# Regrouping the sample tokens of the HGRN2 head into four 32-partition strips for the per-sequence state update

A Trainium2 kernel in raw Bass, reviewed for correctness before it was run.

## The reference

~~~python
import math
import jax
import jax.numpy as jnp
from jax import lax
import numpy as np
D_MODEL = 2048
BATCH = 1
SEQ = 256
DEPTH = 1
DEC_BATCH = 8
DEC_SEQ = 8
PAST_LEN = 2048
PAGE_SIZE = 128
HG_HEADS = 8
HG_DK = 128
HG_DV = 128
HG_WIDTH = HG_HEADS * HG_DV
HG_CHUNK = 64
DA_HEADS = 8
DA_DH = 64
DA_DV = 2 * DA_DH
DA_WIDTH = DA_HEADS * DA_DV
N_BUCKETS = 32
REL_MAX_DISTANCE = 128
Q_BLOCK = 128
D_FF = ((8 * D_MODEL // 3 + 255) // 256) * 256
RMS_EPS = 1e-6
NEG_INF = -1e30
_IN_SIZES = (HG_HEADS * HG_DK, HG_HEADS * HG_DK, HG_WIDTH, HG_WIDTH,
             2 * DA_HEADS * DA_DH, 2 * DA_HEADS * DA_DH, DA_WIDTH, D_MODEL, D_MODEL)
IN_SPLIT_POINTS = tuple(int(s) for s in np.cumsum(_IN_SIZES)[:-1])
N_IN = int(sum(_IN_SIZES))
kernel_name = 'hgrn2_diffattn_gated_hybrid_step'
def rms_norm(x, w):
    xf = x.astype(jnp.float32)
    y = xf * lax.rsqrt(jnp.mean(xf * xf, axis=-1, keepdims=True) + RMS_EPS)
    return (y * w.astype(jnp.float32)).astype(x.dtype)
def t5_bucket(dist):
    n = jnp.maximum(dist, 0)
    max_exact = N_BUCKETS // 2
    nf = jnp.maximum(n, 1).astype(jnp.float32)
    large = max_exact + (jnp.log(nf / max_exact) / math.log(REL_MAX_DISTANCE / max_exact)
                         * (N_BUCKETS - max_exact)).astype(jnp.int32)
    large = jnp.minimum(large, N_BUCKETS - 1)
    return jnp.where(n < max_exact, n, large)
def diff_attend(q, k, v, q_pos, k_pos, bias_table, lam):
    b, lq = q.shape[:2]
    lk = k.shape[1]
    s = jnp.einsum('bqhd,bkhd->bhqk', q.astype(jnp.float32), k.astype(jnp.float32)) * (DA_DH ** -0.5)
    bucket = t5_bucket(q_pos[:, None] - k_pos[None, :])
    s = s + jnp.transpose(bias_table.astype(jnp.float32)[bucket], (2, 0, 1))[None]
    s = jnp.where((k_pos[None, :] <= q_pos[:, None])[None, None], s, NEG_INF)
    p = jax.nn.softmax(s, axis=-1).reshape(b, 2, DA_HEADS, lq, lk)
    pd = p[:, 0] - lam * p[:, 1]
    return jnp.einsum('bhqk,bkhv->bqhv', pd, v.astype(jnp.float32))
def attend_prompt(q, k, v, bias_table, lam):
    b, L = q.shape[:2]
    nb = L // Q_BLOCK
    pos = jnp.arange(L, dtype=jnp.int32)
    kf = k.astype(jnp.float32)
    vf = v.astype(jnp.float32)
    qb = jnp.moveaxis(q.reshape(b, nb, Q_BLOCK, 2 * DA_HEADS, DA_DH), 1, 0)
    pb = pos.reshape(nb, Q_BLOCK)
    o = lax.map(lambda a: diff_attend(a[0], kf, vf, a[1], pos, bias_table, lam), (qb, pb))
    return jnp.moveaxis(o, 0, 1).reshape(b, L, DA_HEADS, DA_DV)
def hgrn2_recurrence(q, f_logit, i, lb, s0):
    b, L, H, dk = q.shape
    dv = i.shape[-1]
    f = lb + (1.0 - lb) * jax.nn.sigmoid(f_logit.astype(jnp.float32))
    g = jnp.log(f)
    kin = 1.0 - f
    c = min(HG_CHUNK, L)
    pad = (-L) % c
    n = (L + pad) // c
    def blk(t):
        t = jnp.pad(t, ((0, 0), (0, pad), (0, 0), (0, 0)))
        return t.reshape(b, n, c, H, t.shape[-1]).transpose(0, 3, 1, 2, 4)
    qc = blk(q.astype(jnp.float32))
    kc = blk(kin)
    vc = blk(i.astype(jnp.float32))
    G = jnp.cumsum(blk(g), axis=3)
    qg = qc * jnp.exp(G)
    kg = kc * jnp.exp(-G)
    causal = jnp.tril(jnp.ones((c, c), dtype=bool))
    A = jnp.where(causal, jnp.einsum('bhncd,bhnsd->bhncs', qg, kg), 0.0)
    o_intra = jnp.einsum('bhncs,bhnsv->bhncv', A, vc)
    G_last = G[:, :, :, -1]
    dS = jnp.einsum('bhncd,bhncv->bhndv', kc * jnp.exp(G_last[:, :, :, None, :] - G), vc)
    decay = jnp.exp(G_last)
    def step(S, xs):
        d, ds = xs
        return d[..., None] * S + ds, S
    s_final, s_prev = lax.scan(step, s0.astype(jnp.float32),
                               (jnp.moveaxis(decay, 2, 0), jnp.moveaxis(dS, 2, 0)))
    o_inter = jnp.einsum('bhncd,nbhdv->bhncv', qg, s_prev)
    o = (o_intra + o_inter).transpose(0, 2, 3, 1, 4).reshape(b, n * c, H, dv)[:, :L]
    return o, s_final.astype(s0.dtype)
def decoder_layer(x, l, s0, past_k, past_v, params):
    (norm_mix_pre, norm_mix_post, norm_ffn_pre, norm_ffn_post, w_in, hg_lb_logits, hg_norm_w,
     lq1, lk1, lq2, lk2, da_subln_w, rel_bias_table, w_branch_hg, w_branch_da, w_out,
     w_ffn_up, w_ffn_down) = params
    b, L, _ = x.shape
    h = rms_norm(x, norm_mix_pre[l])
    u = h @ w_in[l]
    hq, hf, hi, hgate, dq, dk, dv, g_hg, g_da = jnp.split(u, IN_SPLIT_POINTS, axis=-1)
    lb = jnp.cumsum(jax.nn.softmax(hg_lb_logits.astype(jnp.float32), axis=0), axis=0)[l]
    lb = lb.reshape(HG_HEADS, HG_DK)
    o_hg, s_new = hgrn2_recurrence(hq.reshape(b, L, HG_HEADS, HG_DK), hf.reshape(b, L, HG_HEADS, HG_DK),
                                   hi.reshape(b, L, HG_HEADS, HG_DV), lb, s0)
    o_hg = rms_norm(o_hg.astype(x.dtype), hg_norm_w[l]) * jax.nn.silu(hgate.reshape(b, L, HG_HEADS, HG_DV))
    y_hg = o_hg.reshape(b, L, HG_WIDTH) @ w_branch_hg[l]
    q = dq.reshape(b, L, 2 * DA_HEADS, DA_DH)
    k = dk.reshape(b, L, 2 * DA_HEADS, DA_DH)
    v = dv.reshape(b, L, DA_HEADS, DA_DV)
    lam_init = 0.8 - 0.6 * math.exp(-0.3 * l)
    lam = (jnp.exp(jnp.sum(lq1[l].astype(jnp.float32) * lk1[l].astype(jnp.float32)))
           - jnp.exp(jnp.sum(lq2[l].astype(jnp.float32) * lk2[l].astype(jnp.float32))) + lam_init)
    if past_k is None:
        o_da = attend_prompt(q, k, v, rel_bias_table, lam)
    else:
        past_len = past_k.shape[1]
        k_all = jnp.concatenate([past_k, k.astype(past_k.dtype)], axis=1)
        v_all = jnp.concatenate([past_v, v.astype(past_v.dtype)], axis=1)
        q_pos = past_len + jnp.arange(L, dtype=jnp.int32)
        k_pos = jnp.arange(past_len + L, dtype=jnp.int32)
        o_da = diff_attend(q, k_all, v_all, q_pos, k_pos, rel_bias_table, lam)
    o_da = rms_norm(o_da.astype(x.dtype), da_subln_w[l]) * (1.0 - lam_init)
    y_da = o_da.reshape(b, L, DA_WIDTH) @ w_branch_da[l]
    mixed = (jax.nn.sigmoid(g_hg) * y_hg + jax.nn.sigmoid(g_da) * y_da) @ w_out[l]
    x = x + rms_norm(mixed, norm_mix_post[l])
    h = rms_norm(x, norm_ffn_pre[l])
    gate, up = jnp.split(h @ w_ffn_up[l], 2, axis=-1)
    ffn = (jax.nn.silu(gate) * up) @ w_ffn_down[l]
    x = x + rms_norm(ffn, norm_ffn_post[l])
    return x, k, v, s_new
def setup_inputs(seed: int = 0) -> dict:
    key = jax.random.key(seed)
    ks = jax.random.split(key, 26)
    n_pages = PAST_LEN // PAGE_SIZE
    n_used = DEC_BATCH * n_pages
    n_pool = n_used + max(1, n_used // 4)
    f32 = jnp.float32
    def nrm(k, shape, scale):
        return jax.random.normal(k, shape, f32) * scale
    def gain(k, shape):
        return 1.0 + 0.02 * jax.random.normal(k, shape, f32)
    page_table = jax.random.permutation(ks[5], n_pool)[:n_used].reshape(DEC_BATCH, n_pages).astype(jnp.int32)
    return {
        'x_prompt': nrm(ks[0], (BATCH, SEQ, D_MODEL), 1.0),
        'x_sample': nrm(ks[1], (DEC_BATCH, DEC_SEQ, D_MODEL), 1.0),
        'cache_k': nrm(ks[2], (DEPTH, n_pool, PAGE_SIZE, 2 * DA_HEADS, DA_DH), 1.0),
        'cache_v': nrm(ks[3], (DEPTH, n_pool, PAGE_SIZE, DA_HEADS, DA_DV), 1.0),
        'state_hgrn': nrm(ks[4], (DEPTH, DEC_BATCH, HG_HEADS, HG_DK, HG_DV), 0.5),
        'page_table': page_table,
        'norm_mix_pre': gain(ks[6], (DEPTH, D_MODEL)),
        'norm_mix_post': gain(ks[7], (DEPTH, D_MODEL)),
        'norm_ffn_pre': gain(ks[8], (DEPTH, D_MODEL)),
        'norm_ffn_post': gain(ks[9], (DEPTH, D_MODEL)),
        'w_in': nrm(ks[10], (DEPTH, D_MODEL, N_IN), D_MODEL ** -0.5),
        'hg_lb_logits': nrm(ks[11], (DEPTH + 1, HG_HEADS * HG_DK), 0.1),
        'hg_norm_w': gain(ks[12], (DEPTH, HG_DV)),
        'da_lambda_q1': nrm(ks[13], (DEPTH, DA_DH), 0.1),
        'da_lambda_k1': nrm(ks[14], (DEPTH, DA_DH), 0.1),
        'da_lambda_q2': nrm(ks[15], (DEPTH, DA_DH), 0.1),
        'da_lambda_k2': nrm(ks[16], (DEPTH, DA_DH), 0.1),
        'da_subln_w': gain(ks[17], (DEPTH, DA_DV)),
        'rel_bias_table': nrm(ks[18], (N_BUCKETS, 2 * DA_HEADS), 0.5),
        'w_branch_hg': nrm(ks[19], (DEPTH, HG_WIDTH, D_MODEL), HG_WIDTH ** -0.5),
        'w_branch_da': nrm(ks[20], (DEPTH, DA_WIDTH, D_MODEL), DA_WIDTH ** -0.5),
        'w_out': nrm(ks[21], (DEPTH, D_MODEL, D_MODEL), D_MODEL ** -0.5),
        'w_ffn_up': nrm(ks[22], (DEPTH, D_MODEL, 2 * D_FF), D_MODEL ** -0.5),
        'w_ffn_down': nrm(ks[23], (DEPTH, D_FF, D_MODEL), D_FF ** -0.5),
    }
def reference(x_prompt, x_sample, cache_k, cache_v, state_hgrn, page_table, norm_mix_pre, norm_mix_post,
              norm_ffn_pre, norm_ffn_post, w_in, hg_lb_logits, hg_norm_w, da_lambda_q1, da_lambda_k1,
              da_lambda_q2, da_lambda_k2, da_subln_w, rel_bias_table, w_branch_hg, w_branch_da, w_out,
              w_ffn_up, w_ffn_down):
    params = (norm_mix_pre, norm_mix_post, norm_ffn_pre, norm_ffn_post, w_in, hg_lb_logits, hg_norm_w,
              da_lambda_q1, da_lambda_k1, da_lambda_q2, da_lambda_k2, da_subln_w, rel_bias_table,
              w_branch_hg, w_branch_da, w_out, w_ffn_up, w_ffn_down)
    n_seq, n_pages = page_table.shape
    past_len = n_pages * cache_k.shape[2]
    y_p = x_prompt
    y_s = x_sample
    kp_l, vp_l, sp_l, ks_l, vs_l, ss_l = [], [], [], [], [], []
    for l in range(DEPTH):
        s0 = jnp.zeros((x_prompt.shape[0], HG_HEADS, HG_DK, HG_DV), state_hgrn.dtype)
        y_p, kp, vp, sp = decoder_layer(y_p, l, s0, None, None, params)
        past_k = cache_k[l][page_table].reshape(n_seq, past_len, 2 * DA_HEADS, DA_DH)
        past_v = cache_v[l][page_table].reshape(n_seq, past_len, DA_HEADS, DA_DV)
        y_s, ks_, vs_, ss_ = decoder_layer(y_s, l, state_hgrn[l], past_k, past_v, params)
        kp_l.append(kp)
        vp_l.append(vp)
        sp_l.append(sp)
        ks_l.append(ks_)
        vs_l.append(vs_)
        ss_l.append(ss_)
    return (y_p, y_s, jnp.stack(kp_l), jnp.stack(vp_l), jnp.stack(sp_l),
            jnp.stack(ks_l), jnp.stack(vs_l), jnp.stack(ss_l))
_drawn_inputs = setup_inputs
def setup_inputs(seed=0):
    import zlib
    import numpy as np
    out = dict(_drawn_inputs(seed))
    spreads = {}
    factors = {'norm_mix_post': 3.429,
     'norm_ffn_pre': 3.44,
     'norm_ffn_post': 4.814,
     'hg_norm_w': 6.201,
     'da_subln_w': 4.38}
    for name, (base, spread) in spreads.items():
        noise = np.random.default_rng([zlib.crc32(name.encode()), seed]).standard_normal(out[name].shape)
        drawn = base * np.exp(spread * noise) if base else spread * noise
        out[name] = jnp.asarray(drawn.astype(out[name].dtype))
    for name, factor in factors.items():
        out[name] = (out[name] * factor).astype(out[name].dtype)
    return out
~~~

## The kernel before

This version passed the check below.

Parts that the change does not touch are left out, as marked.

~~~python
from contextlib import ExitStack
import concourse.bass as bass
from concourse import mybir
ALU = mybir.AluOpType
ACT = mybir.ActivationFunctionType
AX_X = mybir.AxisListType.X
F32 = mybir.dt.float32
F32R = mybir.dt.float32r
I32 = mybir.dt.int32
P = 128
D_MODEL, D_FF = 2048, 5632
SEQ, NB, NQ = 256, 8, 8
T = SEQ + NB * NQ
HEADS, MAPS, DH, DV = 8, 16, 64, 128
PAGE, PAGES, POOL = 128, 16, 160
PAST = PAGE * PAGES
CHUNK, CHUNKS = 64, T // 64
N_U = 56
DQT, DKT, DVT, GATE = 0, 8, 16, 24
EPS = 1e-6
LAM_INIT = 0.2
SCALE = DH ** -0.5
KT = D_MODEL // P
FT_N = D_FF // P
RAW, HALVES = 8, 4
BIAS_L = 384
NEAR = P + NQ
QUAD = 4
SETS_IN, SETS_U, FIRST = 22, 6, 7
RING = 12
R_BRANCH = 8 * SETS_IN
R_OUT = R_BRANCH + 32
R_UP = R_OUT + 32
R_DOWN = R_UP + 16 * (D_FF // 512)
LAST = NB - 1
AHEAD = 3
# ... lines 37 to 49 left out
ROUND = (items("A", 0, 2) + items("K", 0, 4) + items("A", 2, 4) + items("K", 4, 8) + items("A", 4, 6)
         + items("K", 8, 12) + items("A", 6, 8) + items("K", 12, 16) + items("D", 0, 4) + items("V", 0, 8)
         + items("D", 4, 7) + items("V", 8, 16) + items("D", 7, 8))
PLACES = {item: i % RING for i, item in enumerate(ROUND)}
ROUND_SLOTS = dict(PLACES)
LAST_TAIL = [("V", 0, 0), ("V", 1, 1), ("D", 0, 5), ("D", 1, 6), ("V", 2, 2), ("V", 3, 3), ("V", 4, 4), ("V", 5, 7),
             ("V", 6, 8), ("V", 7, 9), ("D", 2, 10), ("V", 8, 11), ("D", 3, 5), ("V", 9, 6), ("V", 10, 0), ("V", 11, 1),
             ("V", 12, 2), ("V", 13, 3), ("V", 14, 7), ("V", 15, 8)]
LAST_SLOTS = {item: PLACES[item] for item in ROUND if item[0] in "AK"}
LAST_SLOTS.update({(kind, q): slot for kind, q, slot in LAST_TAIL})
IN_LAST = 4
RING_FIRST = Ring(ROUND_SLOTS, {j: (-1, "D", j) for j in range(RAW)})
RING_ROUND = Ring(ROUND_SLOTS, {j: (-1, *h[1:]) for j, h in RING_FIRST.held.items()})
RING_LAST = Ring(LAST_SLOTS, {j: (-1, *h[1:]) for j, h in RING_FIRST.held.items()})
TURNS = len(ROUND) // RING
USED = [FIRST if j < RAW else 0 for j in range(RING)]
MORE = [USED[j] + TURNS * LAST + RING_LAST.uses[j] - SETS_IN - (j < IN_LAST) for j in range(RAW)]
# ... lines 67 to 79 left out
def build(nc, xT, ck, cv, st, pt, w_in, w_hg, w_da, w_out, w_up, w_dn, nrm, hgw, lbl, lamv,
          table, c_ident, c_scan, c_causal, c_own, c_pick, c_hot, c_coef,
          y_T, k_T, v_T, h_p, h_s):
    with ExitStack() as ctx:
        def sb(name, shape, dt=F32, where=None):
            return (where or ctx).enter_context(nc.sbuf_tensor(name, shape, dt))
        def sem(name):
            return ctx.enter_context(nc.semaphore(name))
        uT = nc.dram_tensor("uT", (N_U, P, T), F32, kind="Internal").ap()
        bias_rows = nc.dram_tensor("bias_rows", (MAPS, P, BIAS_L), F32, kind="Internal").ap()
        v_rows = nc.dram_tensor("v_rows", (NB * NQ, HEADS, DV), F32, kind="Internal").ap()
        w_hi = [sb(f"w_hi{j}", [P, 1024], F32R) for j in range(HALVES)]
        w_lo = [sb(f"w_lo{j}", [P, 1024], F32R) for j in range(HALVES)]
        ident = sb("ident", [P, P])
        ones = sb("ones", [P, P])
        ones_r = sb("ones_r", [P, P], F32R)
# ... lines 96 to 102 left out
        lam_s = sb("lam_s", [P, 8])
        pages = sb("pages", [1, NB * PAGES], I32)
        o_all = sb("o_all", [P, KT, T])
        o_hg, o_da = o_all[:, 0:HEADS, :], o_all[:, HEADS:, :]
        stage = [sb(f"stage{j}", [P, 4, T]) for j in range(2)]
        ps = ctx.enter_context(nc.psum_tensor("ps", [P, 8, 512], F32))
        at_ring = ExitStack()
        raw_all = sb("raw", [P, RING, 1024], F32, at_ring)
        raw = [raw_all[:, j, :] for j in range(RING)]
        at_in = ExitStack()
        x_hi = sb("x_hi", [P, KT, T], F32R, at_in)
        x_lo = sb("x_lo", [P, KT, T], F32R, at_in)
        scan_keep = sb("scan_keep", [P, T], F32, at_in)
        rs_all = sb("rs_all", [P, T], F32, at_in)
        causal = sb("causal", [P, T], I32, at_in)
        own = sb("own", [CHUNK, NB // 2], F32, at_in)
        pick = sb("pick", [P, 32], F32, at_in)
        lb_t = sb("lb_t", [P, 8, HEADS], F32, at_in)
        lb, omlb = lb_t[:, 6, :], lb_t[:, 7, :]
        aT = sb("aT", [P, T], F32, at_in)
        at_x = ExitStack()
        x_sq = [sb(f"x_sq{j}", [P, 2, T], F32, at_x) for j in range(3)]
        x_raw = sb("x_raw", [P, KT, T], F32, at_x)
        v_all = sb("v_all", [NB * NQ, HEADS * DV], F32, at_x)
        x_sum = sb("x_sum", [P, T], F32, at_x)
        lam_in = sb("lam_in", [P, 4, DH], F32, at_x)
        lam_p = sb("lam_p", [P, 2, DH], F32, at_x)
        hot = sb("hot", [33, BIAS_L], F32, at_x)
        tab = sb("tab", [33, MAPS], F32, at_x)
        bias_vec = sb("bias_vec", [MAPS, BIAS_L], F32, at_x)
        at_x.close()
        at_r = ExitStack()
        mq, mk, mv = (sb(n, [P, T], F32, at_r) for n in ("mq", "mk", "mv"))
        s0 = sb("s0", [P, NB, DV], F32, at_r)
        mb = sb("mb", [P, 2, 2 * P], F32, at_r)
        q_rows = sb("q_rows", [P, HEADS, 32], F32, at_r)
        q_all = sb("q_all", [P, HEADS, NB * NQ], F32, at_r)
        k_all = sb("k_all", [P, HEADS, NB * NQ], F32, at_r)
        k_own = sb("k_own", [P, HEADS, NQ], F32, at_r)
        p_new = sb("p_new", [NQ, P], F32, at_r)
# ... lines 143 to 149 left out
        sm = sb("sm", [P, 4], F32, at_r)
        rc = sb("rc", [P, 4], F32, at_r)
        state = sb("state", [P, 4, DV], F32, at_r)
        s_all = sb("s_all", [P, PAST + NQ], F32, at_r)
        n_e = sb("n_e", [P, T], F32, at_r)
        at_h = ExitStack()
        kin = sb("kin", [P, T], F32, at_h)
        fg = sb("fg", [P, T], F32, at_h)
        lg = fg
        G = sb("G", [P, T], F32, at_h)
        eG = sb("eG", [P, T], F32, at_h)
        kg = sb("kg", [P, T], F32, at_h)
        kd = fg
        qg = sb("qg", [P, T], F32, at_h)
        v_tok = sb("v_tok", [P, 2, P], F32, at_h)
        i_tok = sb("i_tok", [P, 3, DV], F32, at_h)
        kd_tok = sb("kd_tok", [P, 3, P], F32, at_h)
        o_s0 = sb("o_s0", [P, 2, DV], F32, at_h)
        i_own = sb("i_own", [CHUNK, NB // 2, DV], F32, at_h)
        s_at = sb("s_at", [P, 2, 3 * P], F32, at_h)
        pd2 = sb("pd2", [P, 3 * P], F32, at_h)
        pd = sb("pd", [P, 3 * P], F32, at_h)
        pdt = pd2.rearrange("p (c k) -> p c k", c=3)
        at_h.close()
        at_mix = ExitStack()
        p_keys = sb("p_keys", [P, PAGES, P], F32, at_mix)
        v_new = sb("v_new", [NQ, HEADS * DV], F32, at_mix)
        o_rows = sb("o_rows", [P, 2 * DV], F32, at_mix)
        o_second = sb("o_second", [P, HEADS, NQ], F32, at_mix)
        n_sq = sb("n_sq", [P, T + SEQ], F32, at_mix)
        n_rs, n_rs2 = n_sq[:, 0:T], n_sq[:, T:]
        sq_hi = sb("sq_hi", [P, T + SEQ], F32R, at_mix)
        sq_lo = sb("sq_lo", [P, T + SEQ], F32R, at_mix)
        at_mix.close()
        at_r.close()
        at_in.close()
        at_ring.close()
        sb("raw_kept", [P, RAW, 1024])
# ... lines 188 to 191 left out
        sb("x_hi_kept", [P, KT, T], F32, at_branch)
        s_smp = sb("s_smp", [P, HEADS * NB * NQ], F32, at_branch)
        sb("below_m", [P, 1792], F32, at_branch)
        m_hi = sb("m_hi", [P, KT, T], F32R, at_branch)
# ... lines 196 to 234 left out
        HEAD_LOADS = 16 * 5
# ... lines 236 to 281 left out
        def w_granule(w, q, n):
            return w.rearrange("s q p n -> q s p n")[q][bass.ds(n, 1)].rearrange("a p n -> (a p) n")
        def load(sp, r, slot, src, first=False):
            if not first:
                sp.wait_ge(lo_ready, r - RAW + 1)
            sp.dma_start(raw[slot][:, :], src).then_inc(raw_landed[slot], 16)
        def split_hi(act, r, slot, use, first=False):
            act.wait_ge(raw_landed[slot], 16 * (use + MORE[slot]))
            if not first:
                act.wait_ge(granule_used, r - HALVES + 1)
            act.activation(w_hi[slot % HALVES][:, :], raw[slot][:, :], ACT.Copy).then_inc(hi_ready, 1)
        def split_lo(dve, r, slot, q=None):
            half = (slot if q is None else q) % HALVES
            dve.wait_ge(hi_ready, r + 1)
# ... lines 296 to 362 left out
        NT = [(0, P), (P, P), (2 * P, CHUNK)]
        ROOT_AT = [(0, 0), (1, 0), (0, 1)]
        def token_sums(pe, c, src, bank, at, **flags):
            b, col = ROOT_AT[c]
            for j in range(NT[c][1] // 32):
# ... lines 368 to 370 left out
            return ins
        def first_sums(pe, src, bank, at):
            for c in range(2):
                token_sums(pe, c, src, bank, at, start=True, stop=False)
        def last_sums(pe, src, last, bank, at):
            for c in range(2):
                token_sums(pe, c, last, bank, at, start=False, stop=True)
# ... lines 378 to 383 left out
        def spread_roots(pe, bank):
            for c, (t0, n) in enumerate(NT):
                ins = pe.matmul(ps[:, bank, t0:t0 + n], root[0:n, c:c + 1].broadcast_to([n, P]), ident[0:n, 0:n],
                                start=True, stop=True)
            return ins
# ... lines 389 to 396 left out
        CONSTS = 16 * 12
        def head_loads(pool, h):
            pool.wait_ge(h_pe.sem, h_pe.at(h - 1, "vk"))
            pool.wait_ge(h_vec.sem, h_vec.at(h - 1, "nmax"))
            for dst, tile in ((mq, DQT), (mk, DKT), (mv, DVT)):
                pool.dma_start(dst[:, :], uT[bass.ds(tile + h, 1)].rearrange("a p t -> (a p) t")).then_inc(head_landed, 16)
            for m in range(2):
                skew = bass.AP(bias_rows.tensor, (2 * h + m) * (P * BIAS_L) + P - 1,
# ... lines 405 to 419 left out
        def act_head(act, q, h):
            x = stage[0]
            if q == 1:
                h_act.begin()
                act.wait_ge(set_out, 4 * hg_set(h) + 2)
                act.wait_ge(h_pool.sem, h_pool.last(h - 1))
                h_act.done(act.activation(kin[:, :], x[:, 1, :], ACT.Sigmoid), "ef")
            if q == 2:
                act.wait_ge(h_pe.sem, h_pe.at(h, "vk"))
                h_act.done(act.activation(v_tok[:, :, :], ps[:, 6, 0:2 * P].rearrange("p (c d) -> p c d", c=2),
                                          ACT.Copy), "tok")
                act.wait_ge(h_vec.sem, h_vec.at(h, "kin"))
                h_act.done(act.activation(lg[:, :], fg[:, :], ACT.Ln), "lg")
            if q == 3:
                act.wait_ge(h_vec.sem, h_vec.at(h, "Gd"))
                act.activation(eG[:, :], G[:, :], ACT.Exp)
                act.activation(kg[:, :], G[:, :], ACT.Exp, scale=-1.0)
                h_act.done(act.activation(kd[:, :], lg[:, :], ACT.Exp), "eG")
                act.wait_ge(h_vec.sem, h_vec.at(h, "nmax"))
                for m in range(2):
                    for b, (c0, c1) in enumerate(((0, P), (P, 3 * P))):
                        k = 2 * m + b
                        ins = act.activation(s_at[:, m, c0:c1], s_at[:, m, c0:c1], ACT.Exp,
                                             bias=nmx[:, k:k + 1], accum_out=sm[:, k:k + 1])
                h_act.done(ins, "p")
            if q == 4:
                act.wait_ge(h_pe.sem, h_pe.at(h, "i_t"))
                h_act.done(by_token(act, i_tok, 6), "i_tok")
            if q == 5:
                act.wait_ge(h_pe.sem, h_pe.at(h, "kd_t"))
                h_act.done(by_token(act, kd_tok, 4), "kd_tok")
            if q == 6:
                act.wait_ge(h_pe.sem, h_pe.at(h, "pd_t"))
                h_act.done(act.activation(pdt[:, :, :], ps[:, 5, 0:3 * P].rearrange("p (c d) -> p c d", c=3),
                                          ACT.Copy), "pdt")
                act.wait_ge(h_vec.sem, h_vec.at(h, "st4"))
                h_act.done(act.activation(o_s0[:, :, :], ps[:, 6, 2 * DV:4 * DV].rearrange("p (g d) -> p g d", g=2),
                                          ACT.Copy), "o_s0")
            if q == 7:
                act.wait_ge(h_pe.sem, h_pe.at(h, "pv"))
                h_act.done(act.activation(o_da[:, bass.ds(h, 1), 0:SEQ].rearrange("p a t -> p (a t)"),
                                          ps[:, 6, 0:SEQ], ACT.Copy), "o_att")
        def by_token(act, dst, bank):
            act.activation(dst[:, 0:2, :], ps[:, bank, 0:2 * P].rearrange("p (c d) -> p c d", c=2), ACT.Copy)
            return act.activation(dst[0:CHUNK, 2, :], ps[0:CHUNK, bank, 2 * P:3 * P], ACT.Copy)
        def vec_head(dve, q, h):
            def chain(ins, name):
                h_vec.done(ins, name)
                dve.wait_ge(h_vec.sem, h_vec.at(h, name))
            x = stage[0]
            if q == 1:
                h_vec.begin()
                dve.wait_ge(h_act.sem, h_act.at(h, "ef"))
                chain(dve.tensor_scalar(fg[:, :], kin[:, :], omlb[:, bass.ds(h, 1)], lb[:, bass.ds(h, 1)],
                                        ALU.mult, ALU.add), "fg")
                h_vec.done(dve.tensor_scalar(kin[:, :], fg[:, :], -1.0, 1.0, ALU.mult, ALU.add), "kin")
                dve.wait_ge(h_pe.sem, h_pe.at(h, "scores"))
                for m in range(2):
                    close = mb[:, m, :]
                    dve.scalar_tensor_tensor(s_at[:, m, 0:P], ps[:, 4 + m, 0:P], SCALE, close[:, P:2 * P],
# ... lines 480 to 486 left out
                chain(ins, "max")
                h_vec.done(dve.tensor_scalar(nmx[:, :], mx[:, :], -1.0, None, ALU.mult), "nmax")
            if q == 2:
                dve.wait_ge(h_act.sem, h_act.at(h, "lg"))
                chain(dve.tensor_tensor_scan(G[:, :], scan_keep[:, :], lg[:, :], 0.0, ALU.mult, ALU.add), "G")
                for t0, k, n in ((0, SEQ // CHUNK, CHUNK), (SEQ, NB, NQ)):
                    g = G[:, t0:t0 + k * n].rearrange("p (k n) -> p k n", n=n)
                    ins = dve.tensor_tensor(lg[:, t0:t0 + k * n].rearrange("p (k n) -> p k n", n=n),
                                            g[:, :, n - 1:n].broadcast_to([P, k, n]), g, ALU.subtract)
                h_vec.done(ins, "Gd")
            if q == 3:
                dve.wait_ge(h_act.sem, h_act.at(h, "eG"))
                dve.tensor_tensor(qg[:, :], x[:, 0, :], eG[:, :], ALU.mult)
                dve.tensor_tensor(kg[:, :], kg[:, :], kin[:, :], ALU.mult)
                h_vec.done(dve.tensor_tensor(kd[:, :], kd[:, :], kin[:, :], ALU.mult), "qkd")
            if q == 4:
                dve.wait_ge(h_act.sem, h_act.at(h, "p"))
                chain(dve.reciprocal(rc[:, :], sm[:, :]), "rc")
                chain(dve.tensor_scalar(rc[:, 2:4], rc[:, 2:4], neg_lam[:, 0:1], None, ALU.mult), "rcl")
                spans = ((0, P), (P, 3 * P))
                for b, (c0, c1) in enumerate(spans):
                    ins = dve.tensor_scalar(pd2[:, c0:c1], s_at[:, 1, c0:c1], rc[:, 2 + b:3 + b], None, ALU.mult)
                chain(ins, "pd2")
                for b, (c0, c1) in enumerate(spans):
                    ins = dve.scalar_tensor_tensor(pd[:, c0:c1], s_at[:, 0, c0:c1], rc[:, b:b + 1],
                                                   pd2[:, c0:c1], ALU.mult, ALU.add)
                h_vec.done(ins, "pd")
            def new_state(b, bank):
                for k in range(4 * b, 4 * b + 4):
                    last = SEQ + NQ * k + NQ - 1
                    ins = dve.scalar_tensor_tensor(s0[:, k, :], s0[:, k, :], eG[:, last:last + 1],
                                                   ps[:, bank, k % 4 * DV:(k % 4 + 1) * DV], ALU.mult, ALU.add)
                return ins
            if q == 5:
                dve.wait_ge(h_act.sem, h_act.at(h, "i_tok"))
                h_vec.done(dve.tensor_tensor(
                    i_own[:, :, :], i_tok[0:CHUNK, 2:3, :].broadcast_to([CHUNK, NB // 2, DV]),
                    own[:, :].unsqueeze(2).broadcast_to([CHUNK, NB // 2, DV]), ALU.mult), "own")
                dve.wait_ge(h_pe.sem, h_pe.at(h, "a"))
                dve.sem_inc(passed, 1)
                dve.copy_predicated(aT[:, 0:SEQ], causal[:, 0:SEQ], ps[:, 5, 0:SEQ])
                h_vec.done(dve.copy_predicated(aT[0:CHUNK, SEQ:T], causal[0:CHUNK, SEQ:T], ps[0:CHUNK, 5, SEQ:T]), "aT")
            if q == 6:
                dve.wait_ge(h_pe.sem, h_pe.at(h, "o_s0"))
                chain(dve.tensor_copy(state[:, 0, :], ps[:, 4, 0:DV]), "st1")
                for c in range(1, 4):
                    last = CHUNK * c + CHUNK - 1
                    at = c // 2 * DV
                    ins = dve.scalar_tensor_tensor(state[:, c, :], state[:, c - 1, :], eG[:, last:last + 1],
                                                   ps[:, 4 + 2 * (c % 2), at:at + DV], ALU.mult, ALU.add)
                    chain(ins, f"st{c + 1}")
            if q == 9:
                dve.wait_ge(h_pe.sem, h_pe.at(h, "o"))
                h_vec.done(dve.tensor_copy(o_hg[:, bass.ds(h, 1), :].rearrange("p a t -> p (a t)"),
                                           ps[:, 4, 0:T]), "o")
            if q == 10:
                dve.wait_ge(h_pe.sem, h_pe.at(h, "ds_s"))
                new_state(0, 6)
                h_vec.done(new_state(1, 5), "s_new")
        def pe_head(pe, q, h):
            x, seq = stage[0], range(SEQ // CHUNK)
            span = [slice(CHUNK * c, CHUNK * (c + 1)) for c in range(CHUNKS)]
            rows = [slice(CHUNK * (c % 2), CHUNK * (c % 2) + CHUNK) for c in seq]
            def to_tokens(src, bank):
                pe.sem_inc(passed, 1)
                for j, (t0, n) in enumerate(NT):
                    ins = pe.transpose(ps[0:n, bank, j * P:(j + 1) * P], src[:, t0:t0 + n], ident[:, :])
                return ins
            if q == 0:
                h_pe.begin()
                pe.wait_ge(head_landed, HEAD_LOADS * (h + 1))
                pe.wait_ge(v_vec.sem, v_vec.last(h - 1))
                for m in range(2):
                    own_q, own_k = mq[DH * m:DH * m + DH, :], mk[DH * m:DH * m + DH, :]
                    pe.matmul(ps[:, 4 + m, 0:P], own_q[:, 0:P], own_k[:, 0:P], start=True, stop=True)
                    ins = pe.matmul(ps[:, 4 + m, P:3 * P], own_q[:, P:SEQ], own_k[:, 0:SEQ], start=True, stop=True)
                h_pe.done(ins, "scores")
                for j in range(2):
                    ins = pe.transpose(ps[:, 6, j * P:(j + 1) * P], mv[:, j * P:(j + 1) * P], ident[:, :])
                h_pe.done(ins, "vk")
            if q == 1:
                pe.wait_ge(set_out, 4 * hg_set(h) + 3)
                pe.wait_ge(h_act.sem, h_act.at(h, "tok"))
                h_pe.done(to_tokens(x[:, 2, :], 6), "i_t")
            if q == 3:
                pe.wait_ge(h_vec.sem, h_vec.at(h, "qkd"))
                h_pe.done(to_tokens(kd, 4), "kd_t")
                for t0, n in NT:
                    ins = pe.matmul(ps[0:n, 5, t0:t0 + n], kg[:, t0:t0 + n], qg[:, t0:t0 + n], start=True, stop=True)
                h_pe.done(ins, "a")
            if q == 4:
                pe.wait_ge(h_act.sem, h_act.at(h, "kd_tok"))
                for c in seq:
                    at = c // 2 * DV
                    ins = pe.matmul(ps[:, 4 + 2 * (c % 2), at:at + DV], kd_tok[rows[c], c // 2, :],
                                    i_tok[rows[c], c // 2, :], start=True, stop=True)
                h_pe.done(ins, "ds")
                pe.wait_ge(s0_landed, 16 * h + 16)
                for b in range(NB):
                    g, j = b // 4, b % 4
                    t0, at = SEQ + 32 * g, (2 + g) * DV
                    ins = pe.matmul(ps[32 * j:32 * j + 32, 6, at:at + DV], qg[:, t0:t0 + 32], s0[:, b, :],
                                    start=True, stop=True)
                h_pe.done(ins, "o_s0")
                pe.wait_ge(h_vec.sem, h_vec.at(h, "aT"))
                for j in range(3):
                    ins = pe.transpose(ps[:, 5, j * P:(j + 1) * P], pd[:, j * P:(j + 1) * P], ident[:, :])
                h_pe.done(ins, "pd_t")
            if q == 5:
                pe.wait_ge(h_act.sem, h_act.at(h, "o_s0"))
                pe.matmul(ps[:, 6, 0:P], v_tok[:, 0, :], pdt[:, 0, :], start=True, stop=True)
                pe.matmul(ps[:, 6, P:2 * P], v_tok[:, 0, :], pdt[:, 1, :], start=True, stop=False)
                h_pe.done(pe.matmul(ps[:, 6, P:2 * P], v_tok[:, 1, :], pdt[:, 2, :], start=False, stop=True), "pv")
            if q == 6:
                for j, (t0, n) in enumerate(NT):
                    pe.matmul(ps[:, 4, t0:t0 + n], i_tok[0:n, j, :], aT[0:n, t0:t0 + n], start=True, stop=True)
                    for c in ((1,), (2, 3), ())[j]:
                        pe.matmul(ps[:, 4, span[c]], state[:, c - 1, :], qg[:, span[c]], start=False, stop=True,
                                  skip_group_check=True)
                for g in range(2):
                    t0 = SEQ + 32 * g
                    ins = pe.matmul(ps[:, 4, t0:t0 + 32], o_s0[:, g, :], pick[:, :], start=False, stop=True,
                                    skip_group_check=True)
                h_pe.done(ins, "o")
            if q == 7:
                pe.wait_ge(h_act.sem, h_act.at(h, "o_att"))
                for b in range(2):
                    t = slice(32 * b, 32 * b + 32)
                    ins = pe.matmul(ps[:, 6 - b, :], kd_tok[t, 2, :], i_own[t, :, :], start=True, stop=True)
                h_pe.done(ins, "ds_s")
        def store_set(pool, s, at, tile):
            pool.wait_ge(set_out, 4 * s + 4)
            pool.dma_start(uT[bass.ds(tile, 4)].rearrange("c p t -> p c t"), stage[at][:, :, :]).then_inc(u_stored, 16)
        HEAD_STORES = 16 * 2
        def pool_head(pool, h):
            one = bass.ds(h, 1)
            pool.wait_ge(h_vec.sem, h_vec.at(h, "s_new"))
            pool.sem_inc(passed, 1)
            pool.dma_start(h_p[one].rearrange("a p v -> (a p) v"), state[:, 3, :]).then_inc(head_stored, 16)
            pool.dma_start(h_s.rearrange("b h p v -> h p b v")[one].rearrange("a p b v -> (a p) b v"),
                           s0[:, :, :]).then_inc(head_stored, 16)
        def freed(eng, r, ahead):
            if ahead is None:
                return
            back, kind, q = ahead
# ... lines 632 to 640 left out
        def sync_round(sp, r):
            ring, page_of = ring_of(r), {}
            for kind, q in ring.slot:
                slot = ring.slot[kind, q]
                if kind in "KV":
                    if kind == "K":
                        page_of[q] = sp.value_load(pages[0:1, bass.ds(r * PAGES + q, 1)], min_val=0, max_val=POOL - 1)
                    page = page_of[q]
                    src = (ck if kind == "K" else cv)[bass.ds(page, 1)].rearrange("a p n -> (a p) n")
                else:
                    src = (branch_w(0, q) if kind == "D" and isinstance(r, int) and r == LAST
                           else w_granule(w_in, q, gate_set(r) if kind == "A" else hg_set(r + 1)))
                freed(sp, r, ring.ahead[kind, q])
                sp.dma_start(raw[slot][:, :], src).then_inc(raw_landed[slot], 16)
        def act_pages(act, r, what):
            if what == "q":
# ... lines 657 to 659 left out
                for m in range(2):
                    own = slice(DH * m, DH * m + DH)
                    act.activation(by_head(q_rows[own, :, :], NQ * m, 64, 48),
                                   q_all[own, :, bass.ds(NQ * r, NQ)].rearrange("p (j e) q -> p j e q", e=2),
                                   ACT.Copy, scale=SCALE)
                k_act.done(act.activation(k_own[:, :, :], k_all[:, :, bass.ds(NQ * r, NQ)], ACT.Copy), "q")
# ... lines 666 to 987 left out
        MIX_LOADS = 16 * 4
        BLOCKS = D_MODEL // 512
# ... lines 990 to 1026 left out
        def act_samples(act):
            act.wait_ge(v_vec.sem, v_vec.at(NB - 1, "o"))
            d_act.done(act.activation(s_smp.rearrange("p (h t) -> p h t", h=HEADS), o_da[:, :, SEQ:], ACT.Square), "sq")
            for k in (6, 7):
# ... lines 1031 to 1166 left out
        TOGETHER = 2
# ... lines 1168 to 1194 left out
        HB = D_FF // 512
        FIRST_UP = ([(q, part) for q in range(6) for part in range(2)]
                    + [(q, part) for part in range(2) for q in range(6, 8)])
        GATE_END = FIRST_UP.index((7, 0))
# ... lines 1199 to 1209 left out
        def e_act_root(act):
            act.wait_ge(e_pe2.sem, e_pe2.at(0, "ss"))
            e_act.done(act.activation(rs_ffn[:, :].rearrange("p (b t) -> p b t", b=2), ps[:, 0:2, T:T + T // 2],
                                      ACT.Sqrt, scale=1.0 / D_MODEL, bias=eps_c[:, 0:1]), "rt2")
        def times_root(dve, dst, bank):
            return dve.tensor_tensor(dst[:, :, :], ps[:, bank:bank + 4, 0:T],
                                     rs_ffn[:, :].unsqueeze(1).broadcast_to([P, 4, T]), ALU.mult)
# ... lines 1217 to 1298 left out
        DOWN = FT_N
        MERGED = 3
        Y_BANKS = [4, 2, 6, 4, 2]
        Y_PARTS = [(0, 2), (2, 4), (4, 6), (6, 8), (8, 9), (9, 11), (11, 13), (13, 15), (15, 16)]
        def down(eng, do, end=None):
            for pas in range(2):
                def one(k, q, i, do):
# ... lines 1306 to 1362 left out
        def sync_rest(sp):
# ... lines 1364 to 1381 left out
            sp.wait_ge(copied, 32)
            sp.wait_ge(u_stored, 16 * (SETS_U + NB))
        def act_rest(act):
            act_samples(act)
# ... lines 1386 to 1635 left out
        def _(act):
# ... lines 1637 to 1665 left out
            for n in range(SETS_U - 1, FIRST):
                set_hi(n)
                v = n - (SETS_U - 1)
                act.wait_ge(new_v_turned, v + 1)
                act.activation(v_all[:, 512 * v:512 * v + 512], ps[0:NB * NQ, 4 + v, :], ACT.Copy).then_inc(new_v_kept, 1)
            act.wait_ge(q_zero, 1)
            round_hi(act, 0, "A", 0)
# ... lines 1673 to 1747 left out
        def _(pe):
            for steps in (h_pe, k_pe, v_pe):
                pe.sem_inc(steps.sem, len(steps.names))
            def plain(n, v=None):
                for q in range(8):
                    in_products(pe, 8 * n + q, q, lambda m: pe.wait_ge(set_out, 4 * n + m - 3))
# ... lines 1754 to 1787 left out
        def _(pool):
# ... lines 1789 to 1791 left out
            for dst, src in ((lb_t[:, 0:2, :], lbl), (lam_in[:], lamv.broadcast_to([P, 4, DH])), (coef[:], c_coef),
                             (ident[:], c_ident), (hot[:], c_hot), (tab[0:32, :], table), (scan_keep[:], c_scan),
                             (causal[:], c_causal), (own[:], c_own), (pick[:], c_pick), (hg_w[:], hgw), (pages[:], pt)):
                pool.dma_start(dst, src).then_inc(const_landed, 16)
            for n in range(SETS_U):
                store_set(pool, n, n % 2, 4 * n)
                if n == 1:
                    pool.wait_ge(u_vec.sem, u_vec.at(0, "bias_vec"))
                    pool.dma_start(bias_rows, bias_vec[:, :].unsqueeze(1).broadcast_to([MAPS, P, BIAS_L])).then_inc(bias_stored, 16)
                pool.wait_ge(u_stored, 16 * n + 16)
                pool.sem_inc(stage_free, 1)
            for dst, tile in ((q_all, DQT), (k_all, DKT)):
                pool.dma_start(dst[:, :, :], uT[tile:tile + 8].rearrange("c p t -> p c t")[:, :, SEQ:T]).then_inc(mix_landed, 16)
            pool.wait_ge(bias_stored, 16)
            head_loads(pool, 0)
# ... lines 1807 to 1812 left out
            for dst, tile in ((k_T, DKT), (v_T, DVT)):
                pool.dma_start(dst.rearrange("c p t -> (c p) t"), uT[tile:tile + 8].rearrange("c p t -> (c p) t")).then_inc(copied, 16)
            with pool.Fori(0, LAST) as r:
                pool_round(pool, r)
            pool_round(pool, LAST)
            pool_rest(pool)
def bucket(dist):
    import math
    import numpy as np
    near = 16
    n = np.float32(max(dist, 1))
    far = near + int(np.log(n / np.float32(near)) / np.float32(math.log(128 / near)) * np.float32(near))
    return dist if dist < near else min(far, 31)
def kernel(**inputs):
    import numpy as np
    import concourse.bacc as bacc
    from concourse.bass_utils import run_bass_kernel_spmd
    a = {k: np.asarray(v) for k, v in inputs.items()}
    def cols(v):
        return v.reshape(-1, P).T
# ... lines 1833 to 1835 left out
    w_in = a["w_in"][0]
    hq, hf, hi, ho, dq, dk, dv, gh, gd = np.split(np.arange(w_in.shape[1]), np.cumsum([1024] * 7 + [2048]))
    both = [t.reshape(2, HEADS, DH).transpose(1, 0, 2).reshape(-1) for t in (dq, dk)]
    hg = np.stack([t.reshape(HEADS, P) for t in (hq, hf, hi, ho)], 1).reshape(-1)
    gate = np.stack([t.reshape(4, 512) for t in (gh, gd)], 1).reshape(-1)
    turns = np.stack([gate.reshape(NB, 512), np.roll(hg.reshape(HEADS, 512), -1, 0)], 1).reshape(-1)[:-512]
    columns = np.concatenate(both + [dv, hg[:512], turns])
    scan = np.ones((P, T), np.float32)
    scan[:, 0:SEQ:CHUNK] = 0
    scan[:, SEQ::NQ] = 0
    i = np.arange(CHUNK)
    tri = (i[:, None] <= i[None, :]).astype(np.int32)
    same = (i[:, None] // NQ == i[None, :] // NQ).astype(np.int32)
    causal = np.zeros((P, T), np.int32)
    for c in range(SEQ // CHUNK):
        t0 = c % 2 * CHUNK
        causal[t0:t0 + CHUNK, CHUNK * c:CHUNK * c + CHUNK] = tri
    causal[0:CHUNK, SEQ:T] = tri * same
    hot = np.zeros((33, BIAS_L), np.float32)
    for j in range(BIAS_L):
        dist = 255 - j
        hot[32 if dist < 0 else bucket(dist), j] = 1
    pick = np.zeros((P, 32), np.float32)
    for b in range(4):
        for t in range(NQ):
            pick[32 * b + NQ * b + t, NQ * b + t] = 1
    coef = np.zeros((P, 2), np.float32)
    second = np.arange(P) // NQ % 2 == 1
    coef[~second, 0], coef[second, 1] = 1, -1
    arrays = {
        "xT": np.concatenate([a["x_prompt"][0], a["x_sample"].reshape(NB * NQ, D_MODEL)]).T.reshape(KT, P, T),
        "ck": a["cache_k"][0].reshape(POOL, PAGE, 2, HEADS, DH).transpose(0, 2, 4, 3, 1).reshape(POOL, P, HEADS * PAGE),
        "cv": a["cache_v"][0].reshape(POOL, PAGE, HEADS * DV),
        "st": a["state_hgrn"][0], "pt": a["page_table"].astype(np.int32),
        "w_in": blocks(w_in[:, columns]), "w_hg": blocks(a["w_branch_hg"][0]), "w_da": blocks(a["w_branch_da"][0]),
        "w_out": blocks(a["w_out"][0]), "w_up": blocks(a["w_ffn_up"][0]),
        "w_dn": a["w_ffn_down"][0].reshape(FT_N, P, 2, 1024).transpose(2, 0, 1, 3),
        "nrm": np.stack([cols(a[k][0]) for k in ("norm_mix_pre", "norm_mix_post", "norm_ffn_pre", "norm_ffn_post")], 1),
        "hgw": np.stack([a["hg_norm_w"][0], a["da_subln_w"][0]], 1),
        "lbl": np.stack([cols(v) for v in a["hg_lb_logits"]], 1),
        "lamv": np.stack([a[f"da_lambda_{k}"][0] for k in ("q1", "k1", "q2", "k2")])[None],
        "table": a["rel_bias_table"].reshape(32, 2, HEADS).transpose(0, 2, 1).reshape(32, MAPS),
        "c_ident": np.eye(P, dtype=np.float32), "c_scan": scan,
        "c_causal": causal,
        "c_own": (i[:, None] // NQ % 4 == np.arange(NB // 2)[None, :]).astype(np.float32),
        "c_pick": pick, "c_hot": hot, "c_coef": coef,
    }
    outs = {"y_T": (KT, P, T), "k_T": (HEADS, P, T), "v_T": (HEADS, DV, T), "h_p": (HEADS, P, DV),
            "h_s": (NB, HEADS, P, DV)}
    nc = bacc.Bacc("TRN2", target_bir_lowering=False, num_devices=1)
    arrays = {k: np.ascontiguousarray(v) for k, v in arrays.items()}
    args = [nc.dram_tensor(k, v.shape, mybir.dt.from_np(v.dtype), kind="ExternalInput").ap() for k, v in arrays.items()]
    args += [nc.dram_tensor(k, s, F32, kind="ExternalOutput").ap() for k, s in outs.items()]
    build(nc, *args)
    r = run_bass_kernel_spmd(nc, [arrays], core_ids=[0]).results[0]
    y = r["y_T"].reshape(D_MODEL, T).T
    k = r["k_T"].reshape(HEADS, 2, DH, T).transpose(3, 1, 0, 2).reshape(T, MAPS, DH)
    v = r["v_T"].reshape(HEADS, DV, T).transpose(2, 0, 1)
    return (y[:SEQ].reshape(1, SEQ, D_MODEL), y[SEQ:].reshape(NB, NQ, D_MODEL),
            k[:SEQ].reshape(1, 1, SEQ, MAPS, DH), v[:SEQ].reshape(1, 1, SEQ, HEADS, DV),
            r["h_p"].reshape(1, 1, HEADS, P, DV), k[SEQ:].reshape(1, NB, NQ, MAPS, DH),
            v[SEQ:].reshape(1, NB, NQ, HEADS, DV), r["h_s"].reshape(1, NB, HEADS, P, DV))
~~~

## The change

The per-sequence state increment of the eight sample sequences used two matmuls of 32 rows by 512 columns, fed by a 64-partition masked copy of the values. The change lays the 64 sample tokens out over all 128 partitions as four strips, each holding two sequences that matter and 16 rows that the mask cancels. The masked product then has half the elements per partition, and four matmuls of 256 columns, one per row strip of the PE array, replace the two wide ones. Column-tiled identity matmuls build the strips, and `c_own` becomes a [128, 2] mask.

~~~diff
--- before.py
+++ after.py
@@ -114,9 +114,9 @@
         x_lo = sb("x_lo", [P, KT, T], F32R, at_in)
         scan_keep = sb("scan_keep", [P, T], F32, at_in)
         rs_all = sb("rs_all", [P, T], F32, at_in)
         causal = sb("causal", [P, T], I32, at_in)
-        own = sb("own", [CHUNK, NB // 2], F32, at_in)
+        own = sb("own", [P, 2], F32, at_in)
         pick = sb("pick", [P, 32], F32, at_in)
         lb_t = sb("lb_t", [P, 8, HEADS], F32, at_in)
         lb, omlb = lb_t[:, 6, :], lb_t[:, 7, :]
         aT = sb("aT", [P, T], F32, at_in)
@@ -161,12 +161,12 @@
         kg = sb("kg", [P, T], F32, at_h)
         kd = fg
         qg = sb("qg", [P, T], F32, at_h)
         v_tok = sb("v_tok", [P, 2, P], F32, at_h)
-        i_tok = sb("i_tok", [P, 3, DV], F32, at_h)
+        i_tok = sb("i_tok", [P, 4, DV], F32, at_h)
         kd_tok = sb("kd_tok", [P, 3, P], F32, at_h)
         o_s0 = sb("o_s0", [P, 2, DV], F32, at_h)
-        i_own = sb("i_own", [CHUNK, NB // 2, DV], F32, at_h)
+        i_own = sb("i_own", [P, 2, DV], F32, at_h)
         s_at = sb("s_at", [P, 2, 3 * P], F32, at_h)
         pd2 = sb("pd2", [P, 3 * P], F32, at_h)
         pd = sb("pd", [P, 3 * P], F32, at_h)
         pdt = pd2.rearrange("p (c k) -> p c k", c=3)
@@ -443,12 +443,13 @@
                                              bias=nmx[:, k:k + 1], accum_out=sm[:, k:k + 1])
                 h_act.done(ins, "p")
             if q == 4:
                 act.wait_ge(h_pe.sem, h_pe.at(h, "i_t"))
-                h_act.done(by_token(act, i_tok, 6), "i_tok")
+                by_token(act, i_tok, 6)
+                h_act.done(act.activation(i_tok[:, 3, :], ps[:, 6, 3 * P:4 * P], ACT.Copy), "i_tok")
             if q == 5:
                 act.wait_ge(h_pe.sem, h_pe.at(h, "kd_t"))
-                h_act.done(by_token(act, kd_tok, 4), "kd_tok")
+                h_act.done(act.activation(kd_tok[:, :, :], ps[:, 4, 0:3 * P].rearrange("p (c d) -> p c d", c=3), ACT.Copy), "kd_tok")
             if q == 6:
                 act.wait_ge(h_pe.sem, h_pe.at(h, "pd_t"))
                 h_act.done(act.activation(pdt[:, :, :], ps[:, 5, 0:3 * P].rearrange("p (c d) -> p c d", c=3),
                                           ACT.Copy), "pdt")
@@ -460,9 +461,9 @@
                 h_act.done(act.activation(o_da[:, bass.ds(h, 1), 0:SEQ].rearrange("p a t -> p (a t)"),
                                           ps[:, 6, 0:SEQ], ACT.Copy), "o_att")
         def by_token(act, dst, bank):
             act.activation(dst[:, 0:2, :], ps[:, bank, 0:2 * P].rearrange("p (c d) -> p c d", c=2), ACT.Copy)
-            return act.activation(dst[0:CHUNK, 2, :], ps[0:CHUNK, bank, 2 * P:3 * P], ACT.Copy)
+            act.activation(dst[0:CHUNK, 2, :], ps[0:CHUNK, bank, 2 * P:3 * P], ACT.Copy)
         def vec_head(dve, q, h):
             def chain(ins, name):
                 h_vec.done(ins, name)
                 dve.wait_ge(h_vec.sem, h_vec.at(h, name))
@@ -519,10 +520,10 @@
                 return ins
             if q == 5:
                 dve.wait_ge(h_act.sem, h_act.at(h, "i_tok"))
                 h_vec.done(dve.tensor_tensor(
-                    i_own[:, :, :], i_tok[0:CHUNK, 2:3, :].broadcast_to([CHUNK, NB // 2, DV]),
-                    own[:, :].unsqueeze(2).broadcast_to([CHUNK, NB // 2, DV]), ALU.mult), "own")
+                    i_own[:, :, :], i_tok[:, 3:4, :].broadcast_to([P, 2, DV]),
+                    own[:, :].unsqueeze(2).broadcast_to([P, 2, DV]), ALU.mult), "own")
                 dve.wait_ge(h_pe.sem, h_pe.at(h, "a"))
                 dve.sem_inc(passed, 1)
                 dve.copy_predicated(aT[:, 0:SEQ], causal[:, 0:SEQ], ps[:, 5, 0:SEQ])
                 h_vec.done(dve.copy_predicated(aT[0:CHUNK, SEQ:T], causal[0:CHUNK, SEQ:T], ps[0:CHUNK, 5, SEQ:T]), "aT")
@@ -546,12 +547,15 @@
         def pe_head(pe, q, h):
             x, seq = stage[0], range(SEQ // CHUNK)
             span = [slice(CHUNK * c, CHUNK * (c + 1)) for c in range(CHUNKS)]
             rows = [slice(CHUNK * (c % 2), CHUNK * (c % 2) + CHUNK) for c in seq]
-            def to_tokens(src, bank):
+            def to_tokens(src, bank, tiles):
                 pe.sem_inc(passed, 1)
-                for j, (t0, n) in enumerate(NT):
-                    ins = pe.transpose(ps[0:n, bank, j * P:(j + 1) * P], src[:, t0:t0 + n], ident[:, :])
+                for j, (t0, n) in enumerate(NT[:tiles]):
+                    pe.transpose(ps[0:n, bank, j * P:(j + 1) * P], src[:, t0:t0 + n], ident[:, :])
+                for g, t0 in enumerate((SEQ, SEQ + 16, SEQ + 32, SEQ + 32)):
+                    ins = pe.matmul(ps[32 * g:32 * g + 32, bank, tiles * P:(tiles + 1) * P], src[:, t0:t0 + 32], ident[:, :],
+                                    start=True, stop=True)
                 return ins
             if q == 0:
                 h_pe.begin()
                 pe.wait_ge(head_landed, HEAD_LOADS * (h + 1))
@@ -566,12 +570,12 @@
                 h_pe.done(ins, "vk")
             if q == 1:
                 pe.wait_ge(set_out, 4 * hg_set(h) + 3)
                 pe.wait_ge(h_act.sem, h_act.at(h, "tok"))
-                h_pe.done(to_tokens(x[:, 2, :], 6), "i_t")
+                h_pe.done(to_tokens(x[:, 2, :], 6, 3), "i_t")
             if q == 3:
                 pe.wait_ge(h_vec.sem, h_vec.at(h, "qkd"))
-                h_pe.done(to_tokens(kd, 4), "kd_t")
+                h_pe.done(to_tokens(kd, 4, 2), "kd_t")
                 for t0, n in NT:
                     ins = pe.matmul(ps[0:n, 5, t0:t0 + n], kg[:, t0:t0 + n], qg[:, t0:t0 + n], start=True, stop=True)
                 h_pe.done(ins, "a")
             if q == 4:
@@ -609,11 +613,11 @@
                                     skip_group_check=True)
                 h_pe.done(ins, "o")
             if q == 7:
                 pe.wait_ge(h_act.sem, h_act.at(h, "o_att"))
-                for b in range(2):
-                    t = slice(32 * b, 32 * b + 32)
-                    ins = pe.matmul(ps[:, 6 - b, :], kd_tok[t, 2, :], i_own[t, :, :], start=True, stop=True)
+                for g in range(4):
+                    t, at = slice(32 * g, 32 * g + 32), g % 2 * 2 * DV
+                    ins = pe.matmul(ps[:, 6 - g // 2, at:at + 2 * DV], kd_tok[t, 2, :], i_own[t, :, :], start=True, stop=True)
                 h_pe.done(ins, "ds_s")
         def store_set(pool, s, at, tile):
             pool.wait_ge(set_out, 4 * s + 4)
             pool.dma_start(uT[bass.ds(tile, 4)].rearrange("c p t -> p c t"), stage[at][:, :, :]).then_inc(u_stored, 16)
@@ -1876,9 +1880,9 @@
         "lamv": np.stack([a[f"da_lambda_{k}"][0] for k in ("q1", "k1", "q2", "k2")])[None],
         "table": a["rel_bias_table"].reshape(32, 2, HEADS).transpose(0, 2, 1).reshape(32, MAPS),
         "c_ident": np.eye(P, dtype=np.float32), "c_scan": scan,
         "c_causal": causal,
-        "c_own": (i[:, None] // NQ % 4 == np.arange(NB // 2)[None, :]).astype(np.float32),
+        "c_own": ((np.arange(P)[:, None] - P // 8 * (np.arange(P)[:, None] >= 96)) % 32 // NQ == np.arange(2)[None, :]).astype(np.float32),
         "c_pick": pick, "c_hot": hot, "c_coef": coef,
     }
     outs = {"y_T": (KT, P, T), "k_T": (HEADS, P, T), "v_T": (HEADS, DV, T), "h_p": (HEADS, P, DV),
             "h_s": (NB, HEADS, P, DV)}
~~~

## The check

The check is the build for the chip, then a run in the instruction-level simulator with its race detector on. The run must end, and the outputs must be finite and agree with the reference within bounds. The ways it can end:

A. it passes
B. a data race: two accesses to the same memory (SBUF, PSUM or DRAM) that nothing orders, a PSUM bank conflict among them
C. a semaphore race: a wait that different increments can meet, or an increment or clear that is not ordered with a wait and can change what the wait sees
D. deadlock or hang: instructions wait on each other for ever, whether the build finds the cycle, the simulator stops, or the run times out
E. NaN or inf turns up in an output or on the way
F. wrong values: finite, but they differ from the reference by more than the check allows
G. a read of memory that was never written or still holds another tile's data, or an access out of bounds
H. the build refuses the kernel: no space, an operand or instruction that the hardware rules do not allow, or a check of the builder such as low-precision accumulation
I. the chip stops the program with an error

## The review, before the run

**Strip layout and mask.** `enumerate((SEQ, SEQ + 16, SEQ + 32, SEQ + 32))` gives strips of tokens 0–31, 16–47, 32–63 and 32–63. The last stays inside T = 320.
- In strips 0–2 the mask keeps rows 0–7 and 8–15, which are sequences 0/1, 2/3 and 4/5.
- For p ≥ 96 it uses (p − 16) % 32 // 8, so it keeps rows 112–119 and 120–127, which are tokens 48–63 and sequences 6/7.
- Outputs land in bank 6 at columns 0 and 256, then bank 5 at 0 and 256. That is the order `new_state(0, 6)` and `new_state(1, 5)` read. Values are right if the writes land.

**Uninitialised reads.** `ps[:, 6, 3 * P:4 * P]` and `ps[:, 4, 2 * P:3 * P]` are written on all four quadrants before ACT reads them. `i_tok[0:64, 2]` is still filled for the `o` products. Only `ds_s` uses `kd_tok[:, 2]`. Cancelled rows hold finite neighbours times zero.

**Semaphores.** `by_token` no longer returns an instruction, but its one remaining caller does not use the result. `i_tok`, `kd_tok`, `i_t`, `kd_t`, `own` and `ds_s` each still get one `done` per head. `passed` is unchanged.

**PSUM against other engines.** `i_t` follows the wait on `tok`. `ds` and `o_s0` overwrite bank 6 only after `kd_tok`, which follows `i_tok` on ACT. `kd_t` writes bank 4 after `qkd`, long after DVE read the scores. `ds_s` waits for `o_att`. No new cross-engine overlap was found.

**SBUF overlay.** `i_tok` grows by 512 bytes per partition and `i_own` shrinks by 1024, so the head block drops to 20480 bytes.
- `v_new` still covers `kd_tok`, `o_rows` now lies on `o_s0`, and `o_second` still lies on `i_own`.
- Each of these pairs already overlapped before. The visible waits on the previous round remain.

**Build rules.** Column strip 96 was already used by `o_s0`. Row strip 96 is new, but it is a legal 32-row position. Both inputs of the `i_own` product start at partition 0.

**Row strips sharing a bank (least trusted).** The new loop issues, with nothing between the matmuls:
- g=0, rows 0–31, `ps[:, 6, 0:256]`
- g=1, rows 32–63, `ps[:, 6, 256:512]`
- g=2, rows 64–95, `ps[:, 5, 0:256]`
- g=3, rows 96–127, `ps[:, 5, 256:512]`

Matmuls of one tiling mode on disjoint row strips run in the array together. The Trainium skill's page "TensorE: Matmul & The Clock Gate" gives about 4 ns between their starts, while 256 columns take over 100 ns. So g=0 and g=1 both write bank 6, on all four quadrants, at the same time, and g=2 and g=3 do the same in bank 5.

The skill's page "PSUM — Partial Sum Buffer" says different row tiles may not access one bank at the same time and that software must order them. Disjoint columns do not help, because the conflict is per bank and quadrant. In-order issue and completion does not prevent the overlap.

The rest of the visible head code keeps to this rule:
- Scores send row half m to bank `4 + m`.
- `ds` sends row half c % 2 to bank `4 + 2 * (c % 2)`, although four 128-column results would fit in one bank.
- The old `ds_s` sent its two strips to `6 - b`.

The new `6 - g // 2` is the first visible place where two disjoint row strips share a bank. The new `to_tokens` matmuls are safe: they are column strips with K = 128, each in its own quadrant.

No line in the diff closes this suspicion. The doubt is whether the detector treats two PE writes as able to conflict.

Chances: A 38%, B 47%, C 1%, D 1%, E 1%, F 4%, G 2%, H 5%, I 1%.

Forecast: B.

## The result

The version failed with a data race.

~~~text
PsumBankConflict: PSUM bank conflict (core 0): PE WRITE(ps) and the earlier PE WRITE(ps) both use PSUM bank 6, partitions 0-31, and nothing orders them: the earlier instruction is PE instruction #1640 and engine PE is only synchronized with PE instructions through #1575. PSUM collision: two Tensor Engine matmuls from different row tiles (stationary operands at SBUF partitions 0 and 32, tiling mode 32x128) write the same PSUM bank quadrant (partitions 0-127 and 0-127) without ordering. The PE array runs different row tiles of one tiling mode concurrently; on trn2 this is NRT error 1004 (PSUM_COLLISION) at 4 or more fp32 columns per matmul and silently wrong sums at 1-2 columns. Order the two with a semaphore wait, or put them on different banks. (neuron-cc's scheduler fences such pairs, in a pass concourse does not run; Tile serializes the accesses to each PSUM bank.)
Prior Instruction I-6589 :  PE Matmult wait:S[h_act]>=R[PE_tmp_6586] out=[dt.float32@ps_set+3072:[[4096, 128], [1, 256]]] in=[dt.float32@i_own_set:[[256, 32], [1, 256]], dt.float32@kd_tok_set+256:[[384, 32], [1, 128]]] start_tensor_calc=True stop_tensor_calc=True tile_size=(32, 128) tile_position=(0, 0) 
Current Instruction I-6590 :  PE Matmult out=[dt.float32@ps_set+3328:[[4096, 128], [1, 256]]] in=[dt.float32@i_own_set+8192:[[256, 32], [1, 256]], dt.float32@kd_tok_set+12544:[[384, 32], [1, 128]]] start_tensor_calc=True stop_tensor_calc=True tile_size=(32, 128) tile_position=(32, 0) 
~~~

## Why

**The lines at fault.** The new `ds_s` loop issues four matmuls whose operands lie in four different row strips, with two strips to each bank and no wait between them:

`t, at = slice(32 * g, 32 * g + 32), g % 2 * 2 * DV`
`ins = pe.matmul(ps[:, 6 - g // 2, at:at + 2 * DV], kd_tok[t, 2, :], i_own[t, :, :], start=True, stop=True)`

Since `g // 2` is 0 for g=0 and g=1, both write bank 6. For g=2 and g=3 both write bank 5. Each output covers all 128 partitions, so each pair meets in every quadrant.

**Matching the message.** The two instructions in the report are g=0 and g=1 of this loop.
- Outputs: `ps_set+3072` is 6 × 512, which is bank 6 column 0. `ps_set+3328` is the same bank at column 256.
- Operands: `i_own_set+8192` is 32 rows of 256 elements, and `kd_tok_set+12544` is 32 × 384 + 256. Both therefore start at partition 32.
- The tile positions are (0, 0) and (32, 0) in mode 32x128.
- The earlier instruction carries a wait on `h_act`. That is `pe.wait_ge(h_act.sem, h_act.at(h, "o_att"))`, the only wait in the `q == 7` step. The second instruction has none.

That wait orders PE against ACT. By the message, PE is synchronized with its own instructions only "through #1575". Instruction #1640 is later, so nothing orders g=1 after g=0. Disjoint columns do not help, because the collision is per bank and quadrant.

**Why the version before passed.** The old loop had two row strips and wrote `ps[:, 6 - b, :]`, one bank for each strip. Going from two strips to four while keeping two banks removed that separation.

**Smallest repair (not run).** Two banks can hold two row strips at a time, so one ordering point is needed:

~~~python
for g in (0, 2, 1, 3):
    if g == 1:
        h_pe.done(ins, "ds_half")
        pe.wait_ge(h_pe.sem, h_pe.at(h, "ds_half"))
    t, at = slice(32 * g, 32 * g + 32), g % 2 * 2 * DV
    ins = pe.matmul(...)   # unchanged
~~~

`"ds_half"` must also be entered among the steps of `h_pe`, between `"o"` and `"ds_s"`. Strips 0 and 2 then go to banks 6 and 5. The wait covers both of them, and strips 1 and 3 follow. The column layout that `new_state(0, 6)` and `new_state(1, 5)` read is unchanged. Reordering without the wait would leave g=0 and g=1 unordered. This is a real ordering of the kind the message asks for, so it does not merely silence the check. Restoring the old two-strip form is the alternative that has run and passed.

**Lines with nothing to do with it.** These are the return value dropped from `by_token`, the values in `c_own`, the sizes of `own`, `i_tok` and `i_own`, and the matmuls added to `to_tokens`. The last contract over all 128 partitions and write different quadrants, so they are column tiles and not row tiles.

**Not settled.** The run stopped at the bank 6 pair. The bank 5 pair has the same form but was not reported. Whether the outputs would match the reference once the order is repaired was not run.

## On a chip

Yes, it would do harm on a chip: the skill's PSUM page reports, as measured on trn2, that two TensorE writes from different row tiles of one tiling mode into one bank and quadrant end in error 1004 at four or more fp32 columns, and these matmuls write 256 each. The tool message says the same.

## The review in hindsight

The review named both the cause and the letter. The deciding step was listing the four matmuls with their row strips and banks, and seeing that g=0 and g=1 share bank 6 "with nothing between the matmuls". It then set aside the two arguments that might have excused this, disjoint columns and in-order completion. Comparing with the scores, `ds` and old `ds_s` matmuls, which each give a row half or strip its own bank, showed that the surrounding code already kept a rule the new loop breaks.

It was also right to separate the `to_tokens` matmuls as column strips in different quadrants.

The open doubt, "whether the detector treats two PE writes as able to conflict", kept A at 38%. The visible code could not settle that. The review did cite the prohibition on different row tiles in one bank. It did not add the PSUM page's measurement of error 1004 at four or more columns, which would have made the chip-level case firmer.

## What to carry to other kernels

When a matmul is split into more row strips of the PE array, list each strip with its output bank. Two strips of one tiling mode that start at different SBUF partitions must not write the same PSUM bank and quadrant without a semaphore wait or an explicit drain between them. Disjoint columns and in-order issue are not an ordering. Strips that differ only in output quadrant are column tiles, which this check on row strips does not cover.
